# Earlier start of the plain quad (first weight unit loaded and split in halves, fourth unit pulled forward), fewer warm-up matmuls, PE head loop unrolled, V-split wait moved into values_b

A Trainium2 kernel in raw Bass, reviewed for correctness before it was run.

## The reference

~~~python
import math
import jax, jax.numpy as jnp
from jax import lax
import numpy as np
D_MODEL = 2048
BATCH = 1
SEQ = 512
DEPTH = 1
A_HEADS = 8
A_HEAD_DIM = 64
A_WIDTH = A_HEADS * 2 * A_HEAD_DIM
B_HEADS = 8
B_HEAD_DIM = 128
B_WIDTH = B_HEADS * B_HEAD_DIM
B_GROUPS = ((128, 1), (512, 4), (2048, 16))
C_WIDTH = 1024
C_CONV = 3
N_BRANCH = 3
Q_BLOCK = 128
N_ALIBI = A_HEADS + len(B_GROUPS) * B_HEADS
RMS_EPS = 1e-6
SPLIT_SIZES = ([A_WIDTH] * 4
               + [B_WIDTH] * (3 * len(B_GROUPS))
               + [B_WIDTH]
               + [C_WIDTH] * 4
               + [N_BRANCH * D_MODEL])
N_IN = int(sum(SPLIT_SIZES))
SPLIT_POINTS = [int(v) for v in np.cumsum(SPLIT_SIZES)[:-1]]
kernel_name = "hybrid_diffattn_dilated_shortconv_gated_merge"
def _rmsnorm(x, g):
    xf = x.astype(jnp.float32)
    y = xf * lax.rsqrt(jnp.mean(xf * xf, axis=-1, keepdims=True) + RMS_EPS)
    return (y * g.astype(jnp.float32)).astype(x.dtype)
def _alibi_slopes(n):
    return jnp.asarray(2.0 ** (-8.0 * np.arange(1, n + 1) / n), dtype=jnp.float32)
def _diff_attention(q, k, v, lam, slopes):
    bsz, seq = q.shape[:2]
    nb = seq // Q_BLOCK
    q = q.reshape(bsz, nb, Q_BLOCK, A_HEADS, 2, A_HEAD_DIM).transpose(1, 0, 2, 3, 4, 5)
    k = k.reshape(bsz, seq, A_HEADS, 2, A_HEAD_DIM)
    v = v.reshape(bsz, seq, A_HEADS, 2 * A_HEAD_DIM)
    kpos = jnp.arange(seq)
    scale = A_HEAD_DIM ** -0.5
    def one_block(args):
        qb, i = args
        s = jnp.einsum('bqhmd,bkhmd->bhmqk', qb, k, preferred_element_type=jnp.float32) * scale
        dist = (i * Q_BLOCK + jnp.arange(Q_BLOCK))[:, None] - kpos[None, :]
        s = s - slopes[:, None, None, None] * dist.astype(jnp.float32)
        s = jnp.where(dist >= 0, s, -jnp.inf)
        p = jax.nn.softmax(s, axis=-1)
        p = p[:, :, 0] - lam * p[:, :, 1]
        return jnp.einsum('bhqk,bkhe->bqhe', p.astype(v.dtype), v)
    o = lax.map(one_block, (q, jnp.arange(nb)))
    return o.transpose(1, 0, 2, 3, 4).reshape(bsz, seq, A_HEADS, 2 * A_HEAD_DIM)
def _dilated_group(q, k, v, dilation, n_offsets, slopes):
    bsz, seq, nh, hd = q.shape
    sub = seq // dilation
    nb = -(-sub // Q_BLOCK)
    subp = nb * Q_BLOCK
    def to_sub(t):
        t = t.reshape(bsz, sub, dilation, nh, hd).transpose(0, 2, 1, 3, 4)
        return jnp.pad(t, ((0, 0), (0, 0), (0, subp - sub), (0, 0), (0, 0)))
    def band(t):
        t = jnp.pad(to_sub(t), ((0, 0), (0, 0), (Q_BLOCK, 0), (0, 0), (0, 0)))
        t = t.reshape(bsz, dilation, nb + 1, Q_BLOCK, nh, hd)
        return jnp.concatenate([t[:, :, :-1], t[:, :, 1:]], axis=3)
    qs = to_sub(q).reshape(bsz, dilation, nb, Q_BLOCK, nh, hd)
    kb, vb = band(k), band(v)
    s = jnp.einsum('brnqhd,brnkhd->brnhqk', qs, kb,
                   preferred_element_type=jnp.float32) * (hd ** -0.5)
    qi = jnp.arange(Q_BLOCK)[:, None]
    ki = jnp.arange(2 * Q_BLOCK)[None, :]
    off = Q_BLOCK + qi - ki
    key_idx = (jnp.arange(nb)[:, None, None] - 1) * Q_BLOCK + ki
    valid = (off >= 0) & (off <= n_offsets) & (key_idx >= 0)
    s = s - slopes[:, None, None] * (off * dilation).astype(jnp.float32)
    s = jnp.where(valid[:, None], s, -jnp.inf)
    lse = jax.nn.logsumexp(s, axis=-1, keepdims=True)
    p = jnp.exp(s - lse)
    o = jnp.einsum('brnhqk,brnkhd->brnqhd', p.astype(v.dtype), vb)
    o = o.reshape(bsz, dilation, subp, nh, hd)[:, :, :sub]
    o = o.transpose(0, 2, 1, 3, 4).reshape(bsz, seq, nh, hd)
    lse = lse[..., 0].transpose(0, 1, 2, 4, 3).reshape(bsz, dilation, subp, nh)[:, :, :sub]
    lse = lse.transpose(0, 2, 1, 3).reshape(bsz, seq, nh)
    return o, lse
def setup_inputs(seed: int = 0) -> dict:
    key = jax.random.key(seed)
    ks = jax.random.split(key, 16)
    f32 = jnp.float32
    nrm = lambda k, shape, s: (jax.random.normal(k, shape, f32) * s).astype(f32)
    return {
        "x": nrm(ks[0], (BATCH, SEQ, D_MODEL), 1.0),
        "norm_g": 1.0 + nrm(ks[1], (DEPTH, D_MODEL), 0.02),
        "w_in": nrm(ks[2], (DEPTH, D_MODEL, N_IN), D_MODEL ** -0.5),
        "gate_b": nrm(ks[3], (DEPTH, N_BRANCH * D_MODEL), 0.02),
        "lambda_q1": nrm(ks[4], (DEPTH, A_HEAD_DIM), 0.1),
        "lambda_k1": nrm(ks[5], (DEPTH, A_HEAD_DIM), 0.1),
        "lambda_q2": nrm(ks[6], (DEPTH, A_HEAD_DIM), 0.1),
        "lambda_k2": nrm(ks[7], (DEPTH, A_HEAD_DIM), 0.1),
        "subln_g": 1.0 + nrm(ks[8], (DEPTH, 2 * A_HEAD_DIM), 0.02),
        "conv_w": nrm(ks[9], (DEPTH, C_CONV, C_WIDTH), C_CONV ** -0.5),
        "w_branch_a": nrm(ks[10], (DEPTH, A_WIDTH, D_MODEL), A_WIDTH ** -0.5),
        "w_branch_b": nrm(ks[11], (DEPTH, B_WIDTH, D_MODEL), B_WIDTH ** -0.5),
        "w_branch_c": nrm(ks[12], (DEPTH, C_WIDTH, D_MODEL), C_WIDTH ** -0.5),
        "w_out": nrm(ks[13], (DEPTH, D_MODEL, D_MODEL), D_MODEL ** -0.5),
        "final_g": 1.0 + nrm(ks[14], (D_MODEL,), 0.02),
    }
def reference(x, norm_g, w_in, gate_b, lambda_q1, lambda_k1, lambda_q2, lambda_k2,
              subln_g, conv_w, w_branch_a, w_branch_b, w_branch_c, w_out, final_g):
    bsz, seq, _ = x.shape
    slopes = _alibi_slopes(N_ALIBI)
    slopes_a = slopes[:A_HEADS]
    n_g = len(B_GROUPS)
    for l in range(DEPTH):
        h = _rmsnorm(x, norm_g[l])
        proj = jnp.einsum('bsd,df->bsf', h, w_in[l])
        parts = jnp.split(proj, SPLIT_POINTS, axis=-1)
        aq, ak, av, az = parts[0:4]
        b_qkv = parts[4:4 + 3 * n_g]
        bz = parts[4 + 3 * n_g]
        cb, cc, cx, cz = parts[5 + 3 * n_g:9 + 3 * n_g]
        gates = jax.nn.sigmoid(parts[9 + 3 * n_g] + gate_b[l]).reshape(bsz, seq, N_BRANCH, D_MODEL)
        lam_init = 0.8 - 0.6 * math.exp(-0.3 * l)
        lam = (jnp.exp(jnp.sum(lambda_q1[l] * lambda_k1[l]).astype(jnp.float32))
               - jnp.exp(jnp.sum(lambda_q2[l] * lambda_k2[l]).astype(jnp.float32)) + lam_init)
        oa = _diff_attention(aq, ak, av, lam, slopes_a)
        oa = (_rmsnorm(oa, subln_g[l]) * (1.0 - lam_init)).reshape(bsz, seq, A_WIDTH)
        ya = oa * jax.nn.silu(az)
        outs, lses = [], []
        for g, (window, dil) in enumerate(B_GROUPS):
            q, k, v = [t.reshape(bsz, seq, B_HEADS, B_HEAD_DIM) for t in b_qkv[3 * g:3 * g + 3]]
            o, lse = _dilated_group(q, k, v, dil, window // dil,
                                    slopes[A_HEADS + g * B_HEADS:A_HEADS + (g + 1) * B_HEADS])
            outs.append(o)
            lses.append(lse)
        wgt = jax.nn.softmax(jnp.stack(lses, axis=0), axis=0)
        ob = jnp.sum(wgt[..., None].astype(x.dtype) * jnp.stack(outs, axis=0), axis=0)
        yb = ob.reshape(bsz, seq, B_WIDTH) * jax.nn.silu(bz)
        u = jnp.pad(cc * cx, ((0, 0), (C_CONV - 1, 0), (0, 0)))
        conv = sum(conv_w[l][j] * u[:, j:j + seq] for j in range(C_CONV))
        yc = cb * conv * jax.nn.silu(cz)
        merged = (gates[:, :, 0] * jnp.einsum('bsw,wd->bsd', ya, w_branch_a[l])
                  + gates[:, :, 1] * jnp.einsum('bsw,wd->bsd', yb, w_branch_b[l])
                  + gates[:, :, 2] * jnp.einsum('bsw,wd->bsd', yc, w_branch_c[l]))
        x = x + jnp.einsum('bsd,de->bse', merged, w_out[l])
    return _rmsnorm(x, final_g)
_drawn_inputs = setup_inputs
def setup_inputs(seed=0):
    import zlib
    import numpy as np
    out = dict(_drawn_inputs(seed))
    spreads = {}
    factors = {'norm_g': 3.526,
     'gate_b': 8.0,
     'lambda_q1': 2.884,
     'lambda_k1': 7.938,
     'lambda_q2': 8.0,
     'lambda_k2': 3.275,
     'subln_g': 8.0,
     'final_g': 2.784}
    for name, (base, spread) in spreads.items():
        noise = np.random.default_rng([zlib.crc32(name.encode()), seed]).standard_normal(out[name].shape)
        drawn = base * np.exp(spread * noise) if base else spread * noise
        out[name] = __import__('jax').numpy.asarray(drawn.astype(out[name].dtype))
    for name, factor in factors.items():
        out[name] = (out[name] * factor).astype(out[name].dtype)
    return out
~~~

## The kernel before

This version passed the check below.

Parts that the change does not touch are left out, as marked.

~~~python
import math
from contextlib import ExitStack
from dataclasses import dataclass
import concourse.bass as bass
from concourse import mybir
P = 128
D = 2048
T = 512
KT = D // P
HEADS = 8
HU = 8 * P
RING = 3
NBLK1, NHU1 = 9, 14
W1 = HEADS * NHU1
H, C = T // 2, 512
LAM_INIT = 0.8 - 0.6 * math.exp(-0.3 * 0)
EPS = 1e-6
FAR = 1e30
HIGH = 3e38
SCALE_A = 64 ** -0.5
SCALE_B = 128 ** -0.5
C_MA, C_M0, C_M12, C_MASK = 0, 512, 512 + 515, 1283
C_ID, C_ONE, C_END = 0, 128, 256
S_G, S_SUB, S_CONV = 0, 16, 17
S_END = 41
TO_LINE, TO_LINE_1 = 24, 8
AQ, AK, Q0, K0, Q1, K1, Q2, K2, BZ = range(NBLK1)
AZ = NBLK1
ENTRY = {AQ: 0, Q0: 1, AK: 2, K0: 3} | {b: b for b in range(Q1, NBLK1)}
PRODUCTS, STEPS = 7, 28
UNITS_V = 16
QUADS_V, QUADS_C, QUADS_G, QUADS_O = 7, 11, 17, 2
Q_AQ, Q_A, Q_V = 1, 3, 4
QUADS_B, STEPS_B, NU = 6, 14, 4
R_H = UNITS_V + (QUADS_V - 1) * STEPS
R_G = R_H + W1
R_B = R_G + (QUADS_G - QUADS_V) * STEPS
R_O = R_B + QUADS_B * STEPS_B
X_V = UNITS_V
X_H = X_V + 8 * (QUADS_V - 1)
X_G = X_H + W1
X_K = X_G + STEPS
X_B = X_K + 8 * (QUADS_G - QUADS_V - 1)
X_O = X_B + QUADS_B * STEPS_B
I_O = 2 * QUADS_B
I_C = I_O + NU * QUADS_O
SUMMED = I_C + NU
W11, W12, W21, W22 = range(4)
P1, P5, P6, P2, P7, P3, P4 = range(PRODUCTS)
ORDER_B = [P1, P2, P6, P5, P7, P3, P4]
ON_X, ON_Z, ON_Y = range(3)
CHAIN = [ON_X, ON_Z, ON_X, ON_Y, ON_X, ON_Z, ON_X]
FRESH = [True, True, False, True, False, False, False]
GIVES = [(0, 1, True), (3, -1, True), (1, 1, True), (0, 1, False), (3, -1, False), (1, 1, False), (2, -1, True)]
LAST_OF = {0: 3, 3: 4, 1: 5, 2: 6}
EVICT_AT = {6: 0, 10: 1, 14: 2, 18: 3, 22: 4, 26: 5}
K2_AT, K3_AT = (13, 15, 17, 19), (20, 21, 22, 23)
FIRSTS_AT = {6: 0, 10: 1, 14: 2}
TANH_AT = {20: 0, 24: 3}
SLOT = {0: 0, 3: 0, 1: 1, 2: 1}
GATED = [0, 3, 1, 2]
Y_AT = {0: [7, 9, 10, 11], 2: [9, 10, 11, 13]}
LOAD_AT, SUM_AT, SAVE_AT = 0, 1, 2
SUMS_QUAD, SUM_QUAD_AT = 9, (13, 14, 15, 16)
SUMS_FIRST = (4, 8, 12)
SUMS_LOOP = (4, 8, 12, 16, 20, 24, 28, 32, 36, 40)
TAIL, TAIL_STEP = STEPS * (QUADS_C - QUADS_V) + 8, 20
LAST_ORDER = [(0, 0), (1, 0), (0, 1), (0, 2), (0, 3), (1, 1), (1, 2), (1, 3)]
# ... lines 69 to 71 left out
class Head:
# ... lines 73 to 92 left out
    def loads(self, t):
        n = (X_H + NHU1 * self.k + t) // RING + 1
        return n if self.j is None else NHU1 * self.j + n
def fixed(n):
    return Head(n, n)
def looped(j, k):
    return Head(RING * j + k, k, j)
def first_unit(q):
# ... lines 101 to 124 left out
SPLIT = [Q0, K0]
TURNED = [AQ, AK]
TURN_P = [4, 6, 8, 10]
TURNS = 12
TURN_SPLIT = [0, 1, 2, 3, 4, 6, 8, 10]
TURN_COPY = [5, 7, 9, 11]
def turns_freed(i, idx):
    back = (idx - 2) % TURNS
    kind = TURN_COPY if back in TURN_COPY else TURN_SPLIT
    return kind is TURN_COPY, len(kind) * i + (kind.index(back) + 2 if idx >= 2 else 1)
SPLIT_AT = (0, 2, 4)
X_LOADS = [(0, 1), (1, 1)] + [(k, 2) for k in range(2, KT, 2)]
WARM = 22
SQ_ROUNDS = [range(0, 6), range(6, 11), range(11, KT)]
X_ADDS = KT - 1
def program(nc, wst, wg, ws, x_t, x_tok, cols_d, rows_d, lam_d, const_d, mask_d, out_d):
    f32, f32r = mybir.dt.float32, mybir.dt.float32r
    ALU, ACT, AX = mybir.AluOpType, mybir.ActivationFunctionType, mybir.AxisListType
    c_dram = nc.dram_tensor("c_dram", (QUADS_C, T // P, P, D // 2), f32, kind="Internal").ap()
    b_dram = nc.dram_tensor("b_dram", (2, P, 8, H), f32, kind="Internal").ap()
    y_dram = nc.dram_tensor("y_dram", (3 * HEADS, P, T), f32, kind="Internal").ap()
    g_dram = nc.dram_tensor("g_dram", (3, 4, P, D), f32, kind="Internal").ap()
    z_dram = nc.dram_tensor("z_dram", (HEADS, P, T), f32, kind="Internal").ap()
    s_dram = nc.dram_tensor("s_dram", (SUMMED, 4, P, HU), f32, kind="Internal").ap()
    with ExitStack() as ctx:
        def sb_in(c):
            return lambda name, shape, dt=f32: c.enter_context(nc.sbuf_tensor(name, shape, dt))
        def sem(name):
            return ctx.enter_context(nc.semaphore(name))
# ... lines 154 to 229 left out
        pb = [ctx.enter_context(nc.psum_tensor(f"proj{i}", [P, T], f32)) for i in range(RING)]
        sc_ps = [ctx.enter_context(nc.psum_tensor(f"sc_ps{i}", [P, T], f32)) for i in range(2)]
        tr_ps = [ctx.enter_context(nc.psum_tensor(f"tr_ps{i}", [P, T], f32)) for i in range(2)]
        o_ps = ctx.enter_context(nc.psum_tensor("o_ps", [P, T], f32))
# ... lines 234 to 286 left out
        osum_in, osum_done, osum_stored = sem("osum_in"), sem("osum_done"), sem("osum_stored")
        y_stored = [sem(f"y_stored{b}") for b in range(3)]
        g_stored = [sem(f"g_stored{b}") for b in range(8)]
        out_stored = sem("out_stored")
        hi_done, lo_done, pe_used = sem("hi_done"), sem("lo_done"), sem("pe_used")
        evac_done = sem("evac_done")
        xh_done, xl_done = sem("xh_done"), sem("xl_done")
        xsq_done, xacc_add, ss_done, std_done = sem("xsq_done"), sem("xacc_add"), sem("ss_done"), sem("std_done")
        warm_set = sem("warm_set")
        rcol_done, rrow_done = sem("rcol_done"), sem("rrow_done")
        sq_split = sem("sq_split")
        qh_done, ql_done, t_hi = sem("qh_done"), sem("ql_done"), sem("t_hi")
        m15_hi, m15_lo = sem("m15_hi"), sem("m15_lo")
        lam_sum, lam_exp, lam_set, lam_bc = sem("lam_sum"), sem("lam_exp"), sem("lam_set"), sem("lam_bc")
        s_ready = sem("s_ready")
        t_ready, t_free, tg_free = sem("t_ready"), sem("t_free"), sem("tg_free")
        o_ready, o_free = sem("o_ready"), sem("o_free")
        bias_begun, biased, exp_done, p_ready = sem("bias_begun"), sem("biased"), sem("exp_done"), sem("p_ready")
        silu_done = sem("silu_done")
# ... lines 306 to 333 left out
        def _(sp):
            def load_ring(x, src):
                sp.dma_start(raw[x % RING][:, :], src).then_inc(raw_in[x % RING], 16)
            def ring_free(x):
                x -= RING
                if x < X_V:
                    sp.wait_ge(lo_done, x + 1)
                elif x < X_H or X_K <= x < X_B:
                    q, n = divmod(x - X_V, 8) if x < X_H else divmod(x - X_K, 8)
# ... lines 343 to 345 left out
                    else:
                        sp.wait_ge(lo_done, first_unit(q) + 24 + n - NU + 1)
                elif x < X_G:
                    sp.wait_ge(lo_done, R_H + x - X_H + 1)
                elif x < X_K:
                    sp.wait_ge(lo_done, R_G + x - X_G + 1)
                else:
                    sp.wait_ge(lo_done, R_B + x - X_B + 1)
            def load_k1(q, u):
                sp.dma_start(k1[u], wg[q, W11, :, HU * u:HU * (u + 1)]).then_inc(k1_in[u], 16)
            def load_k2(q, u):
                sp.dma_start(k2[u], wg[q, W22, :, HU * u:HU * (u + 1)]).then_inc(k2_in[u], 16)
            def load_k3(q, u):
                sp.dma_start(k3[u], wg[q, W21, :, HU * u:HU * (u + 1)]).then_inc(k3_in[u], 16)
            def load_12(q, u):
                ring_free(ring_12(q, u))
                load_ring(ring_12(q, u), wg[q, W12, :, HU * u:HU * (u + 1)])
            def load_22(q, u):
                ring_free(ring_22(q, u))
                load_ring(ring_22(q, u), wg[q, W22, :, HU * u:HU * (u + 1)])
            def load_plain(n):
                load_ring(n, wg[0, n // NU, :, HU * (n % NU):HU * (n % NU + 1)])
            sp.dma_start(cols[:, :], cols_d).then_inc(cols_in, 16)
            for g, (k, n) in enumerate(X_LOADS):
                if k in SPLIT_AT:
                    load_plain(SPLIT_AT.index(k))
                sp.dma_start(x_raw[:, k:k + n, :], x_t[k:k + n, :, :].rearrange("k p t -> p k t")).then_inc(x_in[g], 16)
            for n in range(RING, UNITS_V):
                ring_free(n)
                load_plain(n)
                if n == 4:
                    sp.dma_start(masks[:, C_MA:C_M0], mask_d[0, :, C_MA:C_M0]).then_inc(mask_a_in, 16)
                    sp.dma_start(masks[:, C_M0:C_MASK], mask_d[0, :, C_M0:C_MASK]).then_inc(mask_b_in, 16)
                    sp.dma_start(ident[:, :], const_d[:, C_ID:C_ID + P]).then_inc(ident_in, 16)
                if n == 7:
                    for u in range(NU):
                        load_k2(1, u)
# ... lines 383 to 389 left out
            def rest_of_quad(q, last):
# ... lines 391 to 393 left out
                if not last:
                    sp.wait_ge(lo_done, first_unit(q) + 20)
                    for u in range(NU):
                        load_k3(q + 1, u)
                    for u in range(NU):
                        sp.wait_ge(lo_done, first_unit(q) + 20 + u + 1)
                        load_k1(q + 1, u)
                load_22(q, 3)
# ... lines 402 to 412 left out
            with sp.Fori(1, W1 // RING) as i:
                for s in range(RING):
                    slot = (X_H + s) % RING
                    sp.wait_ge(lo_done, RING * i + (R_H + s - RING + 1))
                    sp.dma_start(raw[slot][:, :], wst[bass.ds(RING * i + s, 1), :, :].rearrange("o p f -> p (o f)")).then_inc(raw_in[slot], 16)
            for n in range(RING * (W1 // RING), W1):
                ring_free(X_H + n)
# ... lines 420 to 502 left out
        def _(pe):
# ... lines 504 to 542 left out
            def values_a(i):
                pe.wait_ge(t_free, len(TURN_SPLIT) * i + (1 + 4))
                pe.wait_ge(vl_done, 2 * i + 1)
                pe.wait_ge(o_free, 2 * i + 1)
                for n in range(4):
# ... lines 548 to 563 left out
                                               start=True, stop=True)
                end.then_inc(s_ready, 1)
            def probs_b(i, c):
                pe.wait_ge(p_ready, 8 * i + (5 + c))
                turn(i, TURN_P[c], [pr[:, n * P:(n + 1) * P] for n in range(4)])
                turn(i, TURN_P[c] + 1, [pr[:, n * P:(n + 1) * P] for n in range(4, 6)])
            def values_b(i, bank, free):
                pe.wait_ge(t_free, len(TURN_SPLIT) * i + (1 + len(TURN_SPLIT)))
                pe.wait_ge(tg_free, len(TURN_COPY) * i + (1 + len(TURN_COPY)))
                pe.wait_ge(*free)
                for g in (1, 2):
                    for c in range(4):
                        nc.tensor.matmul(bank[:, c * P:(c + 1) * P], v_g[g][:, c, :], pt_g[:, g - 1, c, :],
                                         start=g == 1 and c == 0, stop=False)
                for n in range(4):
                    bs = slice(32 * n, min(32 * n + 64, P))
                    end = three(as_class(bank[:, :])[:, :, bs], v_hi[:, n, :], v_lo[:, n, :], pt_b[0][:, n, :, bs],
                                pt_b[1][:, n, :, bs], False, n == 3)
                end.then_inc(o_ready, 1)
            def warm():
                pe.wait_ge(warm_set, 1)
                for _ in range(WARM):
                    nc.tensor.matmul(o_ps[:, 0:P], rstd[:, 0:P], rstd[:, 0:P], start=True, stop=True)
            def token_sums():
# ... lines 588 to 599 left out
                    end = nc.tensor.matmul(pb[1][:, n * P:(n + 1) * P], rcol[:, n:n + 1].to_broadcast([P, P]), ident[:, :],
                                           start=True, stop=True)
                end.then_inc(rrow_done, 1)
            def plain_quad():
                for n in range(UNITS_V):
                    half, u = divmod(n, UNITS_V // 2)
                    if n == UNITS_V // 2:
                        pe.wait_ge(std_done, 1)
                        pe.wait_ge(lam_read, 1)
                    pe.wait_ge(lo_done, n + 1)
                    slot = n % RING
                    for kk in range(2):
                        k = 2 * u + kk
                        if half == 0:
                            pe.wait_ge(xl_done, k + 1)
                        for b in range(4):
                            ws = slice(C * kk + P * b, C * kk + P * (b + 1))
                            end = three(plain[half][b][:, :], w_hi[slot][:, ws], w_lo[slot][:, ws], act_hi[:, k, :], act_lo[:, k, :],
                                        k == 0, k == KT - 1)
                    end.then_inc(pe_used, 1)
                    if n == 6:
                        token_sums()
            def first_half(h, w):
                t = 2 * (w - Q0)
                pe.wait_ge(evac_done, NBLK1 * h.i + (ENTRY[w] + 1))
                pe.wait_ge(lo_done, NHU1 * h.i + (R_H + t + 1))
                multiply(h.bank(w), h.slot(t), act_hi, act_lo, 0, True, False)
            def blocks(h):
                i, fresh, last = h.i, h.j is None and h.k == 0, h.j is None and h.k == HEADS - 1
                for w in range(Q0, NBLK1):
# ... lines 630 to 644 left out
                    if 6 <= w < 8:
                        scores_a(i, w - 4)
                    if w == BZ:
                        scores_b(i, 0)
                    if w < 6 and not fresh:
                        probs_b(i - 1, w - 2)
                    if 6 <= w:
                        probs_a(i, w - 5)
                    if w == 5 and not fresh:
                        pe.wait_ge(vl_done, 2 * i)
                        pe.wait_ge(vg_in, 32 * i)
                    pe.wait_ge(lo_done, NHU1 * i + (R_H + t + 2))
                    multiply(h.bank(w), h.slot(t + 1), act_hi, act_lo, 8, False, True)
                    if w == Q0 and not fresh:
                        pe.wait_ge(evac_done, NBLK1 * i + (ENTRY[AK] + 1))
                        squares_a(i - 1, pb[h.bank(AK)])
                    if w == 5:
                        scores_a(i, 1)
                        if not fresh:
# ... lines 664 to 683 left out
            def product(r, operand, banks, p, free=None, after=None, nu=NU):
                hi, lo = operand
                for u in range(nu):
                    pe.wait_ge(lo_done, r + u + 1)
                    slot = (r + u) % RING
                    for s in range(2):
# ... lines 690 to 715 left out
            def between_g(q, p):
                def after(u):
# ... lines 718 to 720 left out
                    if q == QUADS_V:
                        if n == 1:
                            scaled(HEADS - 1, Q2)
                            squares_a(HEADS - 1, pb[0])
                        if n in (1, 3):
                            scores_b(HEADS - 1, (n + 3) // 2)
                        if n in (1, 3, 5):
                            probs_b(HEADS - 1, (n + 1) // 2)
                        if n == 7:
                            pe.wait_ge(vl_done, 2 * HEADS)
                            pe.wait_ge(vg_in, 32 * HEADS)
                            values_b(HEADS - 1, sc_ps[0], (biased, 8 * HEADS + 1))
                    h, at = divmod(STEPS * (q - QUADS_V) + n - TAIL, TAIL_STEP)
                    if 0 <= h < HEADS:
                        turn_tail(h, at)
                return after
            def quad(q, combs):
                for p in range(PRODUCTS):
                    if p in combs:
# ... lines 740 to 742 left out
                    product(first_unit(q) + NU * p, operands_g[p], banks_g(q, p), p, free_g(q, p), between_g(q, p))
            warm()
            plain_quad()
            quad(1, {P5: 1, P6: 2, P7: 3, P4: 4})
            for q in range(2, QUADS_V):
                quad(q, {})
            pe.wait_ge(b_back, 32)
            first_half(fixed(0), Q0)
            blocks(fixed(0))
            first_half(fixed(1), Q0)
            with pe.Fori(0, 2) as j:
                for k in range(1, 4):
                    blocks(looped(j, k))
                    first_half(looped(j, k + 1), Q0)
            blocks(fixed(HEADS - 1))
            quad(QUADS_V, {P5: 5, P6: 6, P7: 7, P4: 8})
            for q in range(QUADS_V + 1, QUADS_G):
                quad(q, {})
            def turn_merged(qb, d):
                pair = qb % 2
                for s in range(2):
                    n = gated(qb - 4, d, s)
                    pe.wait_ge(m_added, gated(qb - 2, d, s))
                    if n > 2:
                        pe.wait_ge(m_copied, n - 2)
                    c0 = C * (2 * pair + d // 2)
                    for kk in range(4):
                        end = nc.tensor.transpose(pairs[3][s][:, P * kk:P * (kk + 1)],
                                                  merged[:, 2 * (d % 2) + s, c0 + P * kk:c0 + P * (kk + 1)], ident[:, :])
# ... lines 772 to 811 left out
            def last_product(r, operand, banks, free):
                hi, lo = operand
                for s, u in LAST_ORDER:
                    if s == 0:
                        pe.wait_ge(lo_done, r + u + 1)
                    if u == 0:
                        pe.wait_ge(free[0], free[1][s])
# ... lines 819 to 837 left out
        def _(act):
# ... lines 839 to 845 left out
            def hi_of(r, src):
                act.wait_ge(pe_used, r + 1)
                nc.scalar.activation(w_hi[r % RING][:, :], src, ACT.Copy).then_inc(hi_done, 1)
            def hi_ring(r, x):
                act.wait_ge(raw_in[x % RING], 16 * (x // RING + 1))
                hi_of(r, raw[x % RING][:, :])
            def hi_g(q, n):
                p, u = divmod(n, NU)
                r = first_unit(q) + n
# ... lines 855 to 881 left out
            def comb_high(n, dst, src, ready):
                act.wait_ge(*ready)
                nc.scalar.activation(dst, src, ACT.Copy).then_inc(comb_hi, 1)
            def split_1(h, t):
                slot, x = h.slot(t + RING), h.raw_slot(t + RING)
                act.wait_ge(raw_in[x], 16 * h.loads(t + RING))
                act.wait_ge(pe_used, NHU1 * h.i + (R_H + t + RING + 1))
                nc.scalar.activation(w_hi[slot][:, :], raw[x][:, :], ACT.Copy).then_inc(hi_done, 1)
            def square_x(k):
                act.wait_ge(xl_done, k + 1)
                nc.scalar.activation(x_raw[:, k, :], x_raw[:, k, :], ACT.Square).then_inc(xsq_done, 1)
            act.wait_ge(cols_in, 16)
            for k in range(KT):
                if k in SPLIT_AT:
                    hi_g(0, SPLIT_AT.index(k))
                act.wait_ge(x_in[[k0 + n > k for k0, n in X_LOADS].index(True)], 16)
                nc.scalar.activation(act_hi[:, k, :], x_raw[:, k, :], ACT.Copy, scale=cols[:, S_G + k:S_G + k + 1]).then_inc(xh_done, 1)
                if k == 6:
                    act.wait_ge(lam_sum, 1)
                    nc.scalar.activation(lam_s[0:1, 2:4], lam_s[0:1, 0:2], ACT.Exp).then_inc(lam_exp, 1)
            def root_of_mean():
                act.wait_ge(ss_done, 1)
                nc.scalar.activation(rcol[:, :], o_ps[:, 0:T // P], ACT.Sqrt, scale=1.0 / D, bias=eps[:, :]).then_inc(std_done, 1)
# ... lines 905 to 910 left out
            def turned(i, idx, dst, n):
                assert idx in TURN_SPLIT
                act.wait_ge(t_ready, TURNS * i + (idx + 1))
                nc.scalar.activation(dst, tr_ps[idx % 2][:, 0:n * P].rearrange("p (n q) -> p n q", n=n),
                                     ACT.Copy).then_inc(t_hi, 1)
            def split_block(i, w):
                act.wait_ge(evac_done, NBLK1 * i + (RING + ENTRY[w] + 1))
                nc.scalar.activation(qk_hi[w][:, :], blk[w][:, :], ACT.Copy).then_inc(qh_done, 1)
            def high_turn(h, b):
                act.wait_ge(a_turned, 2 * h.i + (TURNED.index(b) + 1))
                nc.scalar.activation(qk_hi[b][:, :], pb[h.bank(b)][:, :], ACT.Copy).then_inc(a_hi, 1)
            def load_qa(i):
                for n, b in enumerate(TURNED):
# ... lines 924 to 936 left out
            def turned_b(i, c):
                turned(i, TURN_P[c], pt_b[0][:, :, c, :], 4)
                act.wait_ge(t_ready, TURNS * i + (TURN_P[c] + 2))
                nc.scalar.activation(pt_g[:, :, c, :], tr_ps[1][:, 0:2 * P].rearrange("p (n q) -> p n q", n=2),
                                     ACT.Copy).then_inc(tg_free, 1)
            def exps_a(i, q):
                exps(i, q, sc, [(m * T, m * T + P * (q + 1)) for m in range(2)])
# ... lines 944 to 951 left out
            def high_v(tile):
                nc.scalar.activation(v_hi[:, :, :], tile[:, :, :], ACT.Copy).then_inc(vh_done, 1)
            def squares_o(i, last):
                act.wait_ge(silu_done, 2 * i + 1)
# ... lines 956 to 958 left out
                if last:
                    nc.scalar.activation(o_a[:, :], o_ps[:, :], ACT.Copy).then_inc(o_free, 1)
            def root_o(i, bank):
                act.wait_ge(sq_summed, i + 1)
# ... lines 963 to 1050 left out
            GATE_ORDER = [0, 3, 1, 2]
# ... lines 1052 to 1070 left out
            def take_first(q, p):
# ... lines 1072 to 1074 left out
                if q == QUADS_V and p == 0:
                    act.wait_ge(vl_done, 2 * HEADS)
                if q == QUADS_V and p == 2:
                    act.wait_ge(y_ready, HEADS)
# ... lines 1079 to 1091 left out
                if n == 0:
                    tanh_gate(q, 1)
                if n == 1:
                    store_gate(q, 1)
                if n == 4:
                    tanh_gate(q, 2)
                if n == 5:
                    store_gate(q, 2)
            for n in range(RING, UNITS_V):
                hi_g(0, n)
                if n - RING < len(SQ_ROUNDS):
                    for k in SQ_ROUNDS[n - RING]:
                        square_x(k)
                if n == 6:
                    act.wait_ge(xl_done, 8)
                    for m in range(2):
                        act.dma_start(b_dram[m, :, :, :], b12[m].bitcast(f32)).then_inc(b_saved, 16)
                if n == 9:
                    root_of_mean()
# ... lines 1111 to 1149 left out
            def high_y(b, i):
# ... lines 1151 to 1156 left out
                else:
                    src = {P1: y11, P2: y21, P3: y22}[p]
                nc.scalar.activation(operands_y[b][p][0], src, ACT.Copy).then_inc(yhi_done, 1)
            def load_head(h, n, tile):
                act.dma_start(tile.rearrange("p (s q) -> p s q", s=4),
                              c_dram[QUADS_V + n, :, :, P * h:P * (h + 1)].rearrange("s p q -> p s q")).then_inc(c_in, 16)
            def tail(h, at):
# ... lines 1164 to 1181 left out
                if at == 15:
                    act.wait_ge(c_ut, h + 1)
                    tap = cols[:, S_CONV + 3 * h + 2:S_CONV + 3 * h + 3]
                    nc.scalar.activation(c_b, u_ps[:, :], ACT.Copy, scale=tap).then_inc(c_tap, 1)
                if at == 18:
                    act.wait_ge(c_y, h + 1)
# ... lines 1188 to 1228 left out
            def first_of(qb, p):
# ... lines 1230 to 1242 left out
                for s in range(2):
                    nc.scalar.activation(parts[2 * SLOT[d] + s], bank[s][:, :], ACT.Copy, scale=float(sign)).then_inc(d_first, 1)
            def copy_merged(qb, d):
                pair = qb % 2
                for s in range(2):
                    act.wait_ge(m_turned, gated(qb - 4, d, s))
                    k0, b = 4 * (2 * pair + d // 2), 2 * (d % 2) + s
                    nc.scalar.activation(m_t[:, k0:k0 + 4, P * b:P * (b + 1)], pairs[3][s][:, :].rearrange("p (n q) -> p n q", n=4),
                                         ACT.Copy).then_inc(m_copied, 1)
            def load_x(i):
                b, h = 2 * (i % 2), slice(2 * C * (i // 2), 2 * C * (i // 2 + 1))
                act.dma_start(res[:, b:b + 2, h], x_tok[b:b + 2, :, h].rearrange("s p q -> p s q")).then_inc(res_in[i], 16)
            FIRST_AT = {4: P1, 8: P6, 10: P5}
# ... lines 1256 to 1286 left out
            act.preload_act_table(ACT.Sqrt)
            def square_out(q, d, blocks=(0, 1)):
                for s in blocks:
                    b, cg = 2 * (d % 2) + s, 2 * q + d // 2
# ... lines 1291 to 1324 left out
            def scaled_out(b, lo, hi):
                nc.scalar.activation(res[:, b, lo:hi], res[:, b, lo:hi], ACT.Copy, scale=fcol[:, b:b + 1]).then_inc(fin_s, 1)
            root_of(0, slice(2, 4))
            act.wait_ge(g_done, 8 + 2 + 2 + 1)
# ... lines 1329 to 1335 left out
        def _(dve):
# ... lines 1337 to 1355 left out
            def lo_of(r, src):
                dve.wait_ge(hi_done, r + 1)
                tt(w_lo[r % RING][:, :], src, w_hi[r % RING][:, :].bitcast(f32), ALU.subtract).then_inc(lo_done, 1)
            def lo_g(q, n):
                p, u = divmod(n, NU)
                if q in (0, QUADS_V):
# ... lines 1362 to 1380 left out
            def comb_low(dst, whole, hi, n):
                dve.wait_ge(comb_hi, n)
                tt(dst, whole, hi.bitcast(f32), ALU.subtract).then_inc(comb_lo, 1)
            def sum_unit(m, step):
                if step == 0:
# ... lines 1386 to 1396 left out
            def split_1(h, t):
                slot, x = h.slot(t + RING), h.raw_slot(t + RING)
                dve.wait_ge(hi_done, NHU1 * h.i + (R_H + t + RING + 1))
                tt(w_lo[slot][:, :], raw[x][:, :], w_hi[slot][:, :].bitcast(f32), ALU.subtract).then_inc(lo_done, 1)
            def x_low(k):
                dve.wait_ge(xh_done, k + 1)
                stt(act_lo[:, k, :], x_raw[:, k, :], cols[:, S_G + k:S_G + k + 1], act_hi[:, k, :].bitcast(f32),
                    ALU.mult, ALU.subtract).then_inc(xl_done, 1)
            def add_square_x(k):
                dve.wait_ge(xsq_done, k + 1)
                if k == 1:
                    tt(xacc[:, :], x_raw[:, 0, :], x_raw[:, 1, :], ALU.add).then_inc(xacc_add, 1)
                elif k > 1:
                    dve.wait_ge(xacc_add, k - 1)
                    tt(xacc[:, :], xacc[:, :], x_raw[:, k, :], ALU.add).then_inc(xacc_add, 1)
            dve.wait_ge(cols_in, 16)
            for k in range(KT):
                if k in SPLIT_AT:
                    lo_g(0, SPLIT_AT.index(k))
                x_low(k)
                if k == 3:
                    dve.wait_ge(lam_ones_in, 16 * 2)
                    lam_v = lam_in[:, :].rearrange("o (a b d) -> o a b d", a=2, b=2)
                    link(tt(lam_w[:, :].rearrange("o (a d) -> o a d", a=2), lam_v[:, :, 0, :], lam_v[:, :, 1, :], ALU.mult))
                    nc.vector.reduce_sum(lam_s[:, 0:2], lam_w[:, :].rearrange("o (a d) -> o a d", a=2), AX.X).then_inc(lam_sum, 1)
                    ts(gsub[:, :], cols[:, S_SUB:S_SUB + 1], 1.0 - LAM_INIT, None, ALU.mult)
                if k == 8:
                    dve.wait_ge(lam_exp, 1)
                    link(tt(lam_s[:, 6:7], lam_s[:, 2:3], lam_s[:, 3:4], ALU.subtract))
                    ts(lam_s[:, 4:5], lam_s[:, 6:7], LAM_INIT, None, ALU.add).then_inc(lam_set, 1)
            def reciprocal_root():
# ... lines 1428 to 1439 left out
            def comb_1(step):
# ... lines 1441 to 1444 left out
                if step == 2:
                    tt(f1, f1, as_f32[12][1], ALU.subtract).then_inc(comb_sum, 1)
            def comb_2(step, base):
                if step == 0:
                    dve.wait_ge(comb_sum, base + 1)
                    link(stt(f2, f1, -1.0, as_f32[22][0], ALU.mult, ALU.subtract))
                if step == 1:
                    tt(f2, f2, as_f32[22][1], ALU.subtract).then_inc(comb_sum, 1)
            def comb_3(step):
                if step == 0:
# ... lines 1455 to 1457 left out
                if step == 2:
                    tt(f3, f3, as_f32[12][0], ALU.subtract).then_inc(comb_sum, 1)
            def comb_4(step):
                if step == 0:
# ... lines 1462 to 1464 left out
                if step == 2:
                    tt(f4, f4, as_f32[21][1], ALU.subtract).then_inc(comb_sum, 1)
            def combine_h(w):
                if w == 3:
# ... lines 1469 to 1478 left out
            def scale_block(h, w):
                i, bank = h.i, pb[h.bank(w)]
                if h.j is None and h.k == 0 and w == Q0:
                    dve.wait_ge(rstd_set, 1)
                dve.wait_ge(pe_used, NHU1 * i + (R_H + 2 * (w - Q0) + 2 + RING))
                if w in classed:
                    ins = tt(as_class(blk[w][:, :]), by_class(bank[:, :]), by_class(rstd[:, :]), ALU.mult)
# ... lines 1486 to 1503 left out
            def norm_a(i, q):
# ... lines 1505 to 1508 left out
                link(ts(tmp_a[:, 0:n], sc_a[:, 1, 0:n], rsum[:, 1:2], None, ALU.mult))
                stt(pr[:, 0:n], sc_a[:, 0, 0:n], rsum[:, 0:1], tmp_a[:, 0:n], ALU.mult, ALU.subtract).then_inc(p_ready, 1)
            def low_turn(h, b):
                dve.wait_ge(a_hi, 2 * h.i + (TURNED.index(b) + 1))
                tt(qk_lo[b][:, :], pb[h.bank(b)][:, :], qk_hi[b][:, :].bitcast(f32), ALU.subtract).then_inc(evac_done, 1)
            def bias_b(i, c):
                dve.wait_ge(s_ready, 8 * i + (5 + c))
# ... lines 1516 to 1528 left out
            def turned(i, idx, hi_part, dst, n):
                dve.wait_ge(t_hi, len(TURN_SPLIT) * i + (TURN_SPLIT.index(idx) + 1))
                tt(dst, tr_ps[idx % 2][:, 0:n * P].rearrange("p (n q) -> p n q", n=n), hi_part.bitcast(f32),
                   ALU.subtract).then_inc(t_free, 1)
            def split_block(i, w):
                dve.wait_ge(qh_done, len(SPLIT) * i + (SPLIT.index(w) + 1))
                tt(qk_lo[w][:, :], blk[w][:, :], qk_hi[w][:, :].bitcast(f32), ALU.subtract).then_inc(ql_done, 1)
            def silu(i, idx, w):
                dve.wait_ge(th_ready, 2 * i + (idx + 1))
# ... lines 1538 to 1549 left out
            def low_v(n, tile):
                dve.wait_ge(vh_done, n)
                tt(v_lo[:, :, :], tile[:, :, :], v_hi[:, :, :].bitcast(f32), ALU.subtract).then_inc(vl_done, 1)
            def inverse_a(i, part=slice(0, T)):
                dve.wait_ge(sd_ready, i + 1)
# ... lines 1555 to 1564 left out
            def low_squares(i):
                dve.wait_ge(sq_ready, i + 1)
                tt(sq_lo[:, :], sq_a[:, :], sq_hi[:, :].bitcast(f32), ALU.subtract).then_inc(sq_split, 1)
            def head(h):
                i, fresh, last = h.i, h.j is None and h.k == 0, h.j is None and h.k == HEADS - 1
# ... lines 1570 to 1675 left out
            def low_y(b, i):
                p = ORDER_B[i]
                dve.wait_ge(yhi_done, 7 * b + i + 1)
                src = y_sums[b][p] if p in y_sums[b] else {P1: y11, P2: y21, P3: y22}[p]
                tt(operands_y[b][p][1], src, operands_y[b][p][0].bitcast(f32), ALU.subtract).then_inc(ylo_done, 1)
            def tail(h, at):
                if at == 3:
# ... lines 1683 to 1699 left out
                    stt(c_b, c_b, 0.5, v_ps[:, :], ALU.mult, ALU.mult).then_inc(c_y, 1)
            def take_plain(half, b):
                dve.wait_ge(pe_used, RING + UNITS_V // 2 * (half + 1))
                nc.vector.tensor_copy(gin[:, 4 * half + b, :], plain[half][b][:, :]).then_inc(got, 1)
            def sums_of(q, n):
                for kind, at in ((R3, ADD_3), (R2, ADD_2), (R4, ADD_4)):
                    if n in at:
                        add_units(kind, q, at.index(n))
            for n in range(RING, UNITS_V):
                lo_g(0, n)
                if n - RING < len(SQ_ROUNDS):
                    for k in SQ_ROUNDS[n - RING]:
                        add_square_x(k)
                if n == 6:
                    comb_1(0)
                if n == 7:
                    comb_1(1)
                if n == 8:
                    comb_1(2)
# ... lines 1719 to 1851 left out
            SUM_Y_AT = {1: [2, 4, 5, 8], 3: [1, 5, 5, 9]}
            LOW_Y_AT = {1: [9, 9, 10, 11, 13], 3: [9, 10, 11, 11, 13]}
            for qb in range(QUADS_B):
                for n in range(STEPS_B):
# ... lines 1856 to 1894 left out
                    if qb == 5:
                        if n == 10:
                            dve.wait_ge(m_copied, 8)
                            tt(g1f, m11, m12, ALU.subtract).then_inc(comb_sum, 1)
                        if n == 11:
                            comb_low(o11[1], m11, o11[0], 9)
                        if n == 13:
                            merge(qb, 3)
            def take_o(q, p, blocks=(0, 1)):
                d, sign, first = GIVES[p]
                if blocks == (0,):
# ... lines 1906 to 1917 left out
            SQ_ORDER = [0, 3, 1, 2]
            def times_g(q, d, blocks=(0, 1)):
                for s in blocks:
                    dve.wait_ge(sq_done, 8 * q + 2 * SQ_ORDER.index(d) + s + 1)
# ... lines 1922 to 1932 left out
            for q in range(QUADS_O):
                for n in range(STEPS):
# ... lines 1935 to 1968 left out
                    if q == 0 and n == 11:
                        tt(g3f, m22, m12, ALU.subtract).then_inc(comb_sum, 1)
                    if q == 0 and n == 13:
                        dve.wait_ge(comb_sum, 11)
                        link(tt(g4f, g3f, m11, ALU.add))
                    if q == 0 and n == 17:
                        tt(g4f, g4f, m21, ALU.subtract).then_inc(comb_sum, 1)
                    if q == 0 and n == 14:
                        comb_low(o_t3[1], g3f, o_t3[0], 13)
# ... lines 1978 to 2005 left out
def kernel(**inputs):
# ... lines 2007 to 2065 left out
    args = [nc.dram_tensor(k, a.shape, mybir.dt.from_np(a.dtype), kind="ExternalInput").ap() for k, a in arrays.items()]
    args.append(nc.dram_tensor("out_0", (T // P, P, D), mybir.dt.float32, kind="ExternalOutput").ap())
# ... lines 2068 to 2071 left out
~~~

## The change

The change lets TensorE begin real work sooner. The first weight unit arrives and is split into high and low parts in two 512-column halves with their own semaphores, and unit 3 is loaded and split inside the x loop instead of after it, so fewer warm-up matmuls are needed. The wait for the low part of V moves from before the w == 5 projection to `values_b`, where V is actually read. The PE head loop becomes straight code over `fixed(i)`, which removes its back-edge and register-computed waits.

~~~diff
--- before.py
+++ after.py
@@ -131,11 +131,11 @@
 def turns_freed(i, idx):
     back = (idx - 2) % TURNS
     kind = TURN_COPY if back in TURN_COPY else TURN_SPLIT
     return kind is TURN_COPY, len(kind) * i + (kind.index(back) + 2 if idx >= 2 else 1)
-SPLIT_AT = (0, 2, 4)
+SPLIT_AT = (0, 2, 4, 10)
 X_LOADS = [(0, 1), (1, 1)] + [(k, 2) for k in range(2, KT, 2)]
-WARM = 22
+WARM = 14
 SQ_ROUNDS = [range(0, 6), range(6, 11), range(11, KT)]
 X_ADDS = KT - 1
 def program(nc, wst, wg, ws, x_t, x_tok, cols_d, rows_d, lam_d, const_d, mask_d, out_d):
     f32, f32r = mybir.dt.float32, mybir.dt.float32r
@@ -292,8 +292,9 @@
         evac_done = sem("evac_done")
         xh_done, xl_done = sem("xh_done"), sem("xl_done")
         xsq_done, xacc_add, ss_done, std_done = sem("xsq_done"), sem("xacc_add"), sem("ss_done"), sem("std_done")
         warm_set = sem("warm_set")
+        begin_in, begin_hi, begin_lo = sem("begin_in"), sem("begin_hi"), sem("begin_lo")
         rcol_done, rrow_done = sem("rcol_done"), sem("rrow_done")
         sq_split = sem("sq_split")
         qh_done, ql_done, t_hi = sem("qh_done"), sem("ql_done"), sem("t_hi")
         m15_hi, m15_lo = sem("m15_hi"), sem("m15_lo")
@@ -364,14 +365,20 @@
                 ring_free(ring_22(q, u))
                 load_ring(ring_22(q, u), wg[q, W22, :, HU * u:HU * (u + 1)])
             def load_plain(n):
                 load_ring(n, wg[0, n // NU, :, HU * (n % NU):HU * (n % NU + 1)])
-            sp.dma_start(cols[:, :], cols_d).then_inc(cols_in, 16)
+            sp.dma_start(raw[0][:, 0:C], wg[0, 0, :, 0:C]).then_inc(begin_in, 16)
             for g, (k, n) in enumerate(X_LOADS):
-                if k in SPLIT_AT:
+                if k == 1:
+                    sp.dma_start(raw[0][:, C:2 * C], wg[0, 0, :, C:2 * C]).then_inc(raw_in[0], 16)
+                elif k in SPLIT_AT[1:]:
+                    if SPLIT_AT.index(k) == RING:
+                        ring_free(RING)
                     load_plain(SPLIT_AT.index(k))
                 sp.dma_start(x_raw[:, k:k + n, :], x_t[k:k + n, :, :].rearrange("k p t -> p k t")).then_inc(x_in[g], 16)
-            for n in range(RING, UNITS_V):
+                if k == 0:
+                    sp.dma_start(cols[:, :], cols_d).then_inc(cols_in, 16)
+            for n in range(RING + 1, UNITS_V):
                 ring_free(n)
                 load_plain(n)
                 if n == 4:
                     sp.dma_start(masks[:, C_MA:C_M0], mask_d[0, :, C_MA:C_M0]).then_inc(mask_a_in, 16)
@@ -569,8 +576,9 @@
                 turn(i, TURN_P[c] + 1, [pr[:, n * P:(n + 1) * P] for n in range(4, 6)])
             def values_b(i, bank, free):
                 pe.wait_ge(t_free, len(TURN_SPLIT) * i + (1 + len(TURN_SPLIT)))
                 pe.wait_ge(tg_free, len(TURN_COPY) * i + (1 + len(TURN_COPY)))
+                pe.wait_ge(vl_done, 2 * i + 2)
                 pe.wait_ge(*free)
                 for g in (1, 2):
                     for c in range(4):
                         nc.tensor.matmul(bank[:, c * P:(c + 1) * P], v_g[g][:, c, :], pt_g[:, g - 1, c, :],
@@ -605,12 +613,17 @@
                     half, u = divmod(n, UNITS_V // 2)
                     if n == UNITS_V // 2:
                         pe.wait_ge(std_done, 1)
                         pe.wait_ge(lam_read, 1)
-                    pe.wait_ge(lo_done, n + 1)
+                    if n:
+                        pe.wait_ge(lo_done, n + 1)
                     slot = n % RING
                     for kk in range(2):
                         k = 2 * u + kk
+                        if n == 0 and kk == 0:
+                            pe.wait_ge(begin_lo, 1)
+                        if n == 0 and kk == 1:
+                            pe.wait_ge(lo_done, 1)
                         if half == 0:
                             pe.wait_ge(xl_done, k + 1)
                         for b in range(4):
                             ws = slice(C * kk + P * b, C * kk + P * (b + 1))
@@ -650,9 +663,8 @@
                         probs_b(i - 1, w - 2)
                     if 6 <= w:
                         probs_a(i, w - 5)
                     if w == 5 and not fresh:
-                        pe.wait_ge(vl_done, 2 * i)
                         pe.wait_ge(vg_in, 32 * i)
                     pe.wait_ge(lo_done, NHU1 * i + (R_H + t + 2))
                     multiply(h.bank(w), h.slot(t + 1), act_hi, act_lo, 8, False, True)
                     if w == Q0 and not fresh:
@@ -726,9 +738,8 @@
                             scores_b(HEADS - 1, (n + 3) // 2)
                         if n in (1, 3, 5):
                             probs_b(HEADS - 1, (n + 1) // 2)
                         if n == 7:
-                            pe.wait_ge(vl_done, 2 * HEADS)
                             pe.wait_ge(vg_in, 32 * HEADS)
                             values_b(HEADS - 1, sc_ps[0], (biased, 8 * HEADS + 1))
                     h, at = divmod(STEPS * (q - QUADS_V) + n - TAIL, TAIL_STEP)
                     if 0 <= h < HEADS:
@@ -748,14 +759,11 @@
                 quad(q, {})
             pe.wait_ge(b_back, 32)
             first_half(fixed(0), Q0)
             blocks(fixed(0))
-            first_half(fixed(1), Q0)
-            with pe.Fori(0, 2) as j:
-                for k in range(1, 4):
-                    blocks(looped(j, k))
-                    first_half(looped(j, k + 1), Q0)
-            blocks(fixed(HEADS - 1))
+            for i in range(1, HEADS):
+                first_half(fixed(i), Q0)
+                blocks(fixed(i))
             quad(QUADS_V, {P5: 5, P6: 6, P7: 7, P4: 8})
             for q in range(QUADS_V + 1, QUADS_G):
                 quad(q, {})
             def turn_merged(qb, d):
@@ -889,11 +897,16 @@
                 nc.scalar.activation(w_hi[slot][:, :], raw[x][:, :], ACT.Copy).then_inc(hi_done, 1)
             def square_x(k):
                 act.wait_ge(xl_done, k + 1)
                 nc.scalar.activation(x_raw[:, k, :], x_raw[:, k, :], ACT.Square).then_inc(xsq_done, 1)
+            act.wait_ge(begin_in, 16)
+            nc.scalar.activation(w_hi[0][:, 0:C], raw[0][:, 0:C], ACT.Copy).then_inc(begin_hi, 1)
             act.wait_ge(cols_in, 16)
             for k in range(KT):
-                if k in SPLIT_AT:
+                if k == 1:
+                    act.wait_ge(raw_in[0], 16)
+                    nc.scalar.activation(w_hi[0][:, C:2 * C], raw[0][:, C:2 * C], ACT.Copy).then_inc(hi_done, 1)
+                elif k in SPLIT_AT[1:]:
                     hi_g(0, SPLIT_AT.index(k))
                 act.wait_ge(x_in[[k0 + n > k for k0, n in X_LOADS].index(True)], 16)
                 nc.scalar.activation(act_hi[:, k, :], x_raw[:, k, :], ACT.Copy, scale=cols[:, S_G + k:S_G + k + 1]).then_inc(xh_done, 1)
                 if k == 6:
@@ -1097,9 +1110,10 @@
                     tanh_gate(q, 2)
                 if n == 5:
                     store_gate(q, 2)
             for n in range(RING, UNITS_V):
-                hi_g(0, n)
+                if n > RING:
+                    hi_g(0, n)
                 if n - RING < len(SQ_ROUNDS):
                     for k in SQ_ROUNDS[n - RING]:
                         square_x(k)
                 if n == 6:
@@ -1408,11 +1422,16 @@
                     tt(xacc[:, :], x_raw[:, 0, :], x_raw[:, 1, :], ALU.add).then_inc(xacc_add, 1)
                 elif k > 1:
                     dve.wait_ge(xacc_add, k - 1)
                     tt(xacc[:, :], xacc[:, :], x_raw[:, k, :], ALU.add).then_inc(xacc_add, 1)
+            dve.wait_ge(begin_hi, 1)
+            tt(w_lo[0][:, 0:C], raw[0][:, 0:C], w_hi[0][:, 0:C].bitcast(f32), ALU.subtract).then_inc(begin_lo, 1)
             dve.wait_ge(cols_in, 16)
             for k in range(KT):
-                if k in SPLIT_AT:
+                if k == 1:
+                    dve.wait_ge(hi_done, 1)
+                    tt(w_lo[0][:, C:2 * C], raw[0][:, C:2 * C], w_hi[0][:, C:2 * C].bitcast(f32), ALU.subtract).then_inc(lo_done, 1)
+                elif k in SPLIT_AT[1:]:
                     lo_g(0, SPLIT_AT.index(k))
                 x_low(k)
                 if k == 3:
                     dve.wait_ge(lam_ones_in, 16 * 2)
@@ -1705,9 +1724,10 @@
                 for kind, at in ((R3, ADD_3), (R2, ADD_2), (R4, ADD_4)):
                     if n in at:
                         add_units(kind, q, at.index(n))
             for n in range(RING, UNITS_V):
-                lo_g(0, n)
+                if n > RING:
+                    lo_g(0, n)
                 if n - RING < len(SQ_ROUNDS):
                     for k in SQ_ROUNDS[n - RING]:
                         add_square_x(k)
                 if n == 6:
~~~

## The check

The check is the build for the chip, then a run in the instruction-level simulator with its race detector on. The run must end, and the outputs must be finite and agree with the reference within bounds. The ways it can end:

A. it passes
B. a data race: two accesses to the same memory (SBUF, PSUM or DRAM) that nothing orders, a PSUM bank conflict among them
C. a semaphore race: a wait that different increments can meet, or an increment or clear that is not ordered with a wait and can change what the wait sees
D. deadlock or hang: instructions wait on each other for ever, whether the build finds the cycle, the simulator stops, or the run times out
E. NaN or inf turns up in an output or on the way
F. wrong values: finite, but they differ from the reference by more than the check allows
G. a read of memory that was never written or still holds another tile's data, or an access out of bounds
H. the build refuses the kernel: no space, an operand or instruction that the hardware rules do not allow, or a check of the builder such as low-precision accumulation
I. the chip stops the program with an error

## The review, before the run

**Unit 0, first half.** SP loads `raw[0][:, 0:C]` on `begin_in`. ACT waits 16 and writes `w_hi[0][:, 0:C]`. DVE waits `begin_hi` and writes `w_lo[0][:, 0:C]`. PE waits `begin_lo` at kk 0, where `ws = C*kk + P*b` covers columns 0..511 only. DVE's wait on ACT makes `begin_lo` cover the high part too. Safe.

**Unit 0, second half.** It is loaded at k == 1 on `raw_in[0]`, reaching 16. ACT then gives `hi_done` 1 and DVE gives `lo_done` 1. PE waits `lo_done` 1 at kk 1, columns 512..1023. Concurrent accesses to the other half touch disjoint bytes. `hi_done`, `lo_done` and `raw_in[0]` each still rise once for unit 0, so later counts do not shift.

**Dropped `pe_used` wait.** `hi_of(0)` waited for `pe_used` >= 1, which the offset of RING (seen in `take_plain`) must satisfy before any unit runs. No visible code uses `w_hi[0]` earlier, since `warm()` reads `rstd`. Safe unless hidden setup touches that buffer.

**Unit 3 at k == 10.**
- `SPLIT_AT.index(10)` is 3, equal to RING, so SP runs `ring_free(3)`, which waits `lo_done` >= 1. By then DVE has issued both subtracts in order, having waited on both ACT copies, so all readers of `raw[0]` are done.
- The load raises `raw_in[0]` to 32. `hi_ring` expects 16 * (3 // 3 + 1) = 32.
- The two DMAs on `raw_in[0]` cannot mix, because the second is issued only after the first was consumed.
- `hi_of(3)` waits `pe_used` >= 4, meaning unit 0 is finished on PE. `w_lo[0]` is then rewritten only after `hi_done` 4.

**Deadlock at k == 10.** ACT waits for PE unit 0, which needs `warm_set`, `begin_lo`, `lo_done` 1 and `xl_done` 2. DVE gives the last three at k <= 1. SP's new wait needs only `lo_done` 1, also from k == 1. The lambda exchange (DVE k 3, ACT k 6, DVE k 8) is complete before k 10. There is no cycle.

**No unit done twice.** SP resumes at RING + 1, ACT and DVE skip n == RING, and the square rounds still run at n == 3. The `n == 4` mask loads stay in range.

**cols.** It now follows x block 0. ACT and DVE still wait `cols_in` before using it.

**PE order.** Old: blocks(0), first_half(1), then blocks(i) and first_half(i+1) for i 1..6, then blocks(7). New: the same sequence. `fixed(1..6)` has `fresh` and `last` false. A looped head has i = 3j + k, and 3 * 14 units and 3 * 9 blocks are multiples of RING, so slots and banks should agree with the looped form. The other engines' loops see the same increments.

**vl_done.** The old wait at head i was 2i, for head i-1. `values_b(i-1)` now waits 2(i-1) + 2 = 2i. The tail gives 2*7 + 2 = 16 = 2 * HEADS. A later wait cannot create a cycle that the earlier one did not have. The projection and `scores_a(i, 1)` now run without it, but they read weights, activations and q/k, not V. Head 0 already ran them without any such wait.

**Warm.** 14 or 22 matmuls write the same scratch in `o_ps`. No semaphore counts them.

**Numerics.** The same copies and subtractions run on slices, and the accumulation order is unchanged.

**Least trust.** The moved `vl_done` wait: some hidden buffer reuse could have leaned on it transitively through `pe_used` or `s_ready`. The visible consumers have waits of their own. Second comes the three added semaphores against the 256 on the core that the Trainium skill's overview page gives, of which some are reserved, because the full list is not visible.

A 86%, B 5%, C 2%, D 2%, E 0.5%, F 1%, G 0.5%, H 2.5%, I 0.5%.

Forecast: A

## The result

The version passed the check. It also gave the right result on a Trainium2 chip.

## Which parts matter

Each of these was run through the same check:

- the change without its part at lines 368 to 573 (from `sp.dma_start(cols[:, :], cols_d).then_inc(cols_in, 16)`) of the kernel before: failed with a data race ("RaceCondition: Single-core race (core 0) / WRITE(raw0) without proper synchronization with prior op WRITE(raw0) that updates raw_in0 to 16, but this WRITE only waited on raw_in0 >= 0. Both are SDMA packets (numbered per (queue, engine) ring, over the whole run, in the order their producers registered them): prior is packets on HWDGE queue of SP (qSPDynamicHW) engines 0,1,2,3,4,5,6,7,8,9,10,11,12,13,14,15 (#1 on engine 0); current is packets on HWDGE queue of SP (qSPDynamicHW) engines 0,1,2,3,4,5,6,7,8,9,10,11,12,13,14,15 (#10 on engine 0): same ring (eng")
- the change without its part at lines 609 to 613 (from `pe.wait_ge(lo_done, n + 1)`) of the kernel before: passed the check
- the change without its part at lines 752 to 895 (from `first_half(fixed(1), Q0)`) of the kernel before: deadlocked ("DeadlockException: Deadlock detected! / simulate(): machine quiescent with 10 timeline(s) still parked — deadlock: /   core 0 I-1107: parked on SemWait { wait: SyncWait { sync_type: semaphore, id: 168, ant_name: Some("begin_lo"), wait_mode: sem_ge_imm, wait_value: Some(1), wait_reg: None }, receive_overhead_ns: 12 }")

## Why

The run ended with no race reported and with values inside the bounds. The riskiest places hold for these reasons.

**Reloading raw[0] for unit 3.** The load at k == 10 overwrites the buffer that both halves of unit 0 came through. In code order SP issues the first half load before the x loop and the second at k == 1. At k == 10 it reaches `ring_free(RING)`, which for x = 3 becomes `sp.wait_ge(lo_done, x + 1)` with x = 0, so `lo_done` >= 1. That increment sits on DVE's second-half subtract. This subtract follows `dve.wait_ge(hi_done, 1)` and, earlier in DVE's order, the first-half subtract behind `begin_hi`. Both half loads and all four reads of `raw[0]` therefore lie before the overwrite.

The slip to fear is pulling the load forward without the wait, and the first run with a part left out shows it. It kept `SPLIT_AT = (0, 2, 4, 10)` but had the old SP loop, which calls `load_plain(3)` at k == 10 with no `ring_free`. The detector reported WRITE(raw0) after WRITE(raw0), "this WRITE only waited on raw_in0 >= 0". Counting SP's loads from 0, beginning with the load of `cols` before that loop, the first `load_plain` is number 1 and `load_plain(3)` is number 10. This agrees with "#1" and "#10" if each load takes one number. Both writes were on one queue, which did not count as an order. The Trainium skill's DMA page says the same of the hardware: descriptors on one queue start in order, but their writes need not finish in order.

**Counts on raw_in[0].** The first half reports on `begin_in` and only the second on `raw_in[0]`. Unit 0 therefore still brings that semaphore to 16, and unit 3 to the 32 that `hi_ring` expects. Had both halves used `raw_in[0]`, it would stand at 32 before unit 3 was loaded (not run).

**The chain of the first half.** It runs SP `begin_in`, ACT `begin_hi`, DVE `begin_lo`, PE. The third run restored the old ACT code (and the old PE loop), so nothing raised `begin_hi`. DVE's `dve.wait_ge(begin_hi, 1)` stands before its subtract that raises `begin_lo`. PE reaches `pe.wait_ge(begin_lo, 1)` in unit 0, after `warm()`. By the code, PE waits for DVE, and DVE waits for an ACT copy that is no longer there. The message names the `begin_lo` wait; the `begin_hi` wait is read from the code. This was a missing producer, and the run says nothing for or against the unrolled loop.

**PE's split wait.** The second run put back the single `pe.wait_ge(lo_done, n + 1)` and passed. PE's wait on `begin_lo` can thus be replaced by the old wait on `lo_done` before both halves. In the new code unit 0 waits on `lo_done` only at kk 1. The wait on `begin_lo` lets PE start on columns 0 to 511 while the other half is still being split.

**Unit 3 processed once.** ACT and DVE process it at k == 10, and `if n > RING` skips it later. Without the guards, `hi_done` and `lo_done` would run one ahead (not run). ACT's wait for `pe_used` at that point needs unit 0 on PE, whose DVE inputs are ready by k == 1, so no cycle forms.

**The head loop.** The old order was blocks(0), first_half(1), then blocks(i) and first_half(i + 1) for i = 1 to 6, then blocks(7). The new loop gives the same order.

**The V wait.** The old wait `2 * i` at head i served head i - 1. `values_b(i - 1)` now waits 2(i - 1) + 2, the same number, before V is read.

The evidence does not isolate everything. The first run also left out the load that raises `begin_in` and the new `vl_done` wait, but stopped at the raw race, so whether that wait is needed was not shown. The unrolled loop and `WARM = 14` were not run apart from the rest, and parts of the code are left out.

## On a chip

The version also gave the right result on a Trainium2 chip, so the simulator's verdict was borne out there. One good run does not rule out a rare timing in which an ordering is missing. This rests on the stated chip result and on the Trainium skill's DMA page, by which loads on one queue are not ordered in their writes.

## The review in hindsight

The forecast of A was right. The deciding step was the unit 3 paragraph: "SP runs `ring_free(3)`, which waits `lo_done` >= 1", followed by the count of `raw_in[0]` to 32. The run without the SP change raced at exactly that buffer, so the review had found the wait that carries the change.

The first-half chain was also traced correctly. Breaking its ACT link deadlocked with PE parked on `begin_lo`.

There is one small gap. "DVE has issued both subtracts in order" speaks of issue, while the overwrite needs the first subtract to have finished reading. The argument rests on DVE completing in order. The detector accepted this in the full version, and again where PE waited only on `lo_done`.

"Least trust" went to the moved `vl_done` wait. No run isolates it, so that choice is neither confirmed nor refuted.

## What to carry to other kernels

When a load into a ring buffer is pulled forward, check that the wait that frees the slot moves with it: here the earlier load without it raced, although both writes sat on one DMA queue. When a unit is split into pieces, give the early piece its own semaphore and recount the old one, so that later waits keep their values. A new semaphore chain needs the producer of every wait in it, since leaving out the ACT producer parked PE for ever. A failing run with a part left out speaks only for the failure it reaches first.
